# A change to a kernel

A Trainium2 kernel in raw Bass. Each change is traced through the code before it is run; then its result is given, and at the end why.

## The inputs

From the reference program:

~~~python
D_MODEL = 1024
BATCH = 1
SEQ = 256
DEPTH = 2
GRID_W = 64
CTX_LEN = 256
Q_BLOCK = 128
ROPE_BASE = 10000.0
EPS = 1e-6
MLA_HEADS = 8
MLA_NOPE = 64
MLA_ROPE = 32
MLA_QK = MLA_NOPE + MLA_ROPE
MLA_V = 64
MLA_Q_RANK = 384
MLA_KV_RANK = 256
GQA_HEADS = 8
GQA_KV_HEADS = 2
GQA_GROUP = GQA_HEADS // GQA_KV_HEADS
GQA_DIM = 64
FOUR_GROUPS = 4
FOUR_GROUP_DIM = 128
FOUR_WIDTH = FOUR_GROUPS * FOUR_GROUP_DIM
D_FF = 2816
CONV_W = 3
N_BRANCH = 3
KV_COLS = MLA_KV_RANK + MLA_ROPE + 2 * GQA_KV_HEADS * GQA_DIM
Q_COLS = MLA_Q_RANK + GQA_HEADS * GQA_DIM
FOUR_START = KV_COLS + Q_COLS
GATE_START = FOUR_START + FOUR_WIDTH
IN_COLS = GATE_START + N_BRANCH * D_MODEL
N_MIXERS = 3
D_HEAD = 64
ROT_DIM = D_HEAD // 4
ROPE_THETA = 500000.0
PLE_DIM = 256
RMS_EPS = 1e-6
NEG_INF = -1e30
N_NORMS = 8
A_PAIRS = ((128, 1), (512, 4), (2048, 16))
A_HEADS = 8
A_BLOCK = 64
B_HEADS = 16
B_KV_HEADS = 4
B_RADIUS = 128
B_BLOCK = 128
C_HEADS = 16
NA_ROWS = 8
NA_COLS = 16
NA_QC = 16
def setup_inputs(seed=0):
    out = dict(first_inputs(seed))
    for name, value in second_inputs(seed + 1).items():
        if name != "x":
            out[name + "_2"] = value
    return out
def setup_inputs(seed=0):
    import zlib
    import numpy as np
    out = dict(_drawn_inputs(seed))
    spreads = {}
    factors = {'g_norm1': 8.0,
     'g_norm2': 5.304,
     'g_cq': 8.0,
     'g_ckv': 8.0,
     'g_qn_mla': 8.0,
     'g_kn_mla': 8.0,
     'g_qn_gqa': 8.0,
     'g_kn_gqa': 8.0,
     'conv_b': 6.952,
     'b_sink_2': 8.0,
     'norm_g_2': 8.0}
    for name, (base, spread) in spreads.items():
        noise = np.random.default_rng([zlib.crc32(name.encode()), seed]).standard_normal(out[name].shape)
        drawn = base * np.exp(spread * noise) if base else spread * noise
        out[name] = __import__('jax').numpy.asarray(drawn.astype(out[name].dtype))
    for name, factor in factors.items():
        out[name] = (out[name] * factor).astype(out[name].dtype)
    return out
~~~

## The kernel

This version passes the check below. Parts that the changes do not touch are left out, as marked.

~~~python
from contextlib import ExitStack
import itertools
import numpy as np
import concourse.bass as bass
from concourse import mybir
F32 = mybir.dt.float32
F32R = mybir.dt.float32r
ALU = mybir.AluOpType
ACT = mybir.ActivationFunctionType
AX_X = mybir.AxisListType.X
P = 128
T = 256
NT = T // P
# ... lines 14 to 18 left out
T_COS = T // 2 + 1
# ... lines 20 to 22 left out
GQA_H, GQA_KV, DH = 8, 2, 64
FG, FD = 4, 128
# ... lines 25 to 36 left out
A_G, A_H = 3, 8
A_PAIRS = ((128, 1), (512, 4), (2048, 16))
B_H, B_KV = 16, 4
# ... lines 40 to 43 left out
SK, SN = 2, 512
TURN_LAG, VALUE_LAG = 3, 4
# ... lines 46 to 49 left out
CTX, LAT = 0, 1
# ... lines 51 to 76 left out
MOD_SLOTS, MOD_W = 4, 32
# ... lines 78 to 80 left out
    def __init__(self, kind, counts, before, l=None, s=None, which=None, splits=None, full=None, kc=None, units=None,
                 w=None, conv=None, name=None, heads=None, chunks=None, part=None, j=None, half=None, dup=None, wide=None, blocks=None, pad=None, mod=None):
# ... lines 83 to 85 left out
        self.j, self.half, self.dup, self.wide, self.blocks, self.pad, self.mod = j, half, dup, wide, blocks, pad, mod
# ... lines 87 to 94 left out
    def attend(name, heads, blocks, s, mod=None):
# ... lines 96 to 184 left out
    stages, before = [], dict.fromkeys(COUNTS, 0)
    for kind, counts, args in out:
        stages.append(Stage(kind, counts, before, **args))
        before = {k: before[k] + counts[k] for k in COUNTS}
# ... lines 189 to 193 left out
def turn_banks(st, s):
    per = st.blocks * 2 * P // SN
    return [st.tk + per * s + j for j in range(per)]
# ... lines 197 to 211 left out
    if st.kind not in ("gates", "up") or st.units < 2 * PAIRS:
# ... lines 213 to 218 left out
def rounds(st, j, i, h, ring, lead=0):
    per = len(slot_shapes(st.kc))
    return i * (PAIRS * per // ring) + ((st.n + lead + j * per + h) // ring + 1)
def over_units(eng, st, body, chain=None, steps=0):
# ... lines 223 to 240 left out
def at(x, n=1):
    return slice(x, x + n) if isinstance(x, int) else bass.ds(x, n)
def wait_count(eng, sem, value):
    if not isinstance(value, int) or value > 0:
        eng.wait_ge(sem, value)
# ... lines 246 to 253 left out
        self.eng, self.sem, self.n, self.extra = eng, sem, 0, 0
# ... lines 255 to 260 left out
def build(nc, dram, out):
    with ExitStack() as ctx:
        def sem(name):
            return ctx.enter_context(nc.semaphore(name))
# ... lines 265 to 281 left out
        rden = sb("rden", [P, 16])
# ... lines 283 to 312 left out
        sizes = [("qkv", NT * C_GATE), ("qT", MLA_H * T), ("qgT", GQA_H // 2 * T), ("gT", 24 * T), ("kT", MLA_H * 2 * T),
                 ("kgT", GQA_KV * 2 * T), ("v", 2 * NT * MLA_H * MLA_V), ("vg", 2 * NT * GQA_KV * DH)]
        o1, n1 = offsets(sizes)
        W_A, W_B = 3 * A_G * A_H * DH, (B_H + 2 * B_KV) * DH
        sizes = [("qkv", NT * W_A), ("qT", 12 * T), ("kT", 12 * T), ("sm", 4 * 513), ("mask", N_MASK + N_ORDER), ("pT", DEPTH * 2 * T)]
        o2, n2 = offsets(sizes)
        (qkv1, qT1, qgT, gT, kT1, kgT, v1, vg, oThi1, oTlo1, fThi1, fTlo1,
         qkvA, qkvB, kdupB, sgate, sgained, qT2, kT2, sm, mask, order, pT, phi, plo, oThi2, oTlo2, fThi2, fTlo2) = region(max(n1, n2), [
             ("b1_qkv", 0, [P, NT, C_GATE], F32),
             ("b1_qT", o1["qT"], [P, MLA_H, T], F32),
             ("b1_qgT", o1["qgT"], [P, GQA_H // 2, T], F32),
             ("b1_gT", o1["gT"], [P, 24, T], F32),
             ("b1_kT", o1["kT"], [P, MLA_H, 2 * T], F32),
             ("b1_kgT", o1["kgT"], [P, GQA_KV, 2 * T], F32),
             ("b1_v", o1["v"], [P, 2 * NT, MLA_H, MLA_V], F32),
             ("b1_vg", o1["vg"], [P, 2 * NT, GQA_KV, DH], F32),
# ... lines 329 to 334 left out
             ("b2_kdup", 8192, [P, NT, B_KV, 2, DH], F32),
# ... lines 336 to 354 left out
        kdup1 = sil.reshape([P, 2 * T])[:, :].rearrange("p (t k e d) -> p t k e d", t=NT, e=2, d=DH)
# ... lines 356 to 361 left out
        ident = const("ident", P)
# ... lines 363 to 370 left out
        G0 = [ctx.enter_context(nc.psum_tensor(f"G{b}", [P, SN], F32)) for b in range(2)]
        S = ctx.enter_context(nc.psum_tensor("S", [P, 4 * SN], F32))
        TB = [ctx.enter_context(nc.psum_tensor(f"TB{b}", [P, SN], F32)) for b in range(2)]
# ... lines 374 to 401 left out
        rs_ready = sem("rs_ready")
        rows_ready = sem("rows_ready")
        s_done = sem("s_done")
        max_done = sem("max_done")
        exp_done = sem("exp_done")
        latent_turned = sem("latent_turned")
        latent_keys = sem("latent_keys")
        latent_queries = sem("latent_queries")
        rden_ready = sem("rden_ready")
        rden_spread = sem("rden_spread")
        four_sums = sem("four_sums")
        four_hi = sem("four_hi")
        gate_diag = sem("gate_diag")
        final_rows = sem("final_rows")
        conv_mid = sem("conv_mid")
        conv_done = sem("conv_done")
        silu_done = sem("silu_done")
        ffn_done = sem("ffn_done")
# ... lines 420 to 443 left out
        pair_done = sem("pair_done")
        pair_free = sem("pair_free")
# ... lines 446 to 468 left out
        mods = [st for st in STAGES if st.mod]
        mod_base = {st: sum(z.mod[2] for z in mods[:n]) for n, st in enumerate(mods)}
        def mod_source(st, i):
            l, first, count, _ = st.mod
# ... lines 473 to 487 left out
        def value_bank(st, p):
            return G0[0] if st.mod else G0[p % 2]
        def lead_steps(st, n):
            last = max(st.mod[3])
# ... lines 492 to 524 left out
        def split_weights(st, j, i, k, on_slot, which=None):
# ... lines 526 to 533 left out
        def over_chunks(eng, st, split, before, between, after, chain=None, steps=0):
# ... lines 535 to 548 left out
        def loaded(n):
            if not isinstance(n, int):
                return slice(0, SK), slice(0, SN)
# ... lines 552 to 559 left out
            return slice(0, shapes[h]), slice(0, width)
# ... lines 561 to 586 left out
        def pick(q, outs):
            srcs = [TB[q % 2][0:dst.shape[0], n * T:(n + 1) * T] for n, (dst, _, _) in enumerate(outs)]
            return [(src, dst, sc, bi) for src, (dst, sc, bi) in zip(srcs, outs)]
        def turned(st):
# ... lines 591 to 593 left out
            elif st.kind == "gqat":
                keys = slice(st.s * T, (st.s + 1) * T)
                outs = [(kgT[:, g, keys], None, None) for g in range(GQA_KV)]
                if st.full:
                    outs += [(qgT[:, c, :], None, None) for c in range(GQA_H // 2)]
            elif st.kind == "mlat" and not st.full:
                keys = slice(st.s * T, (st.s + 1) * T)
# ... lines 601 to 604 left out
        def prob_banks(st, s):
            to = probT[s // 2 % 2]
            nb, t = st.blocks, s % 2
            per = SN // P
            return [(q, [(TB[q % 2][:, :].rearrange("p (c n) -> p c n", c=per),
                          to[:, n * per:(n + 1) * per, t * P:(t + 1) * P], None, None)])
                    for n, q in enumerate(turn_banks(st, s))]
        def before(st, kind):
            return [z for z in STAGES[:STAGES.index(st)] if z.kind == kind][-1]
        def parts_of(st):
            if st.kind != "ctrans":
                return {}
            return {q: (2 * n, 2 * n + len(parts)) for n, (q, parts) in enumerate(turned(st))}
# ... lines 618 to 624 left out
        def _(sp):
# ... lines 626 to 715 left out
        def _(pe):
            def mod_unit(st, i):
                g = mod_base[st] + i
                pe.wait_ge(mod_full[g % 2], 16 * MOD_SLOTS * SK * (g // 2 + 1))
                for c in range(SK):
                    for z in range(MOD_SLOTS):
                        mm = pe.matmul(G0[1][z * MOD_W:(z + 1) * MOD_W - 2 * i, :], silz[:, z * SK + c, 2 * i:MOD_W],
                                       modw[:, g % 2 * MOD_SLOTS + z, c, :], start=i == 0 and c == 0,
                                       stop=i == st.mod[2] - 1 and c == SK - 1, skip_group_check=True)
                mm.then_inc(mod_used, 1)
            def mod_fold(st):
                pe.wait_ge(mod_copied, mods.index(st) + 1)
                n = 2 * st.mod[2]
                for q in range(SN // P):
                    mm = pe.matmul(G0[1][:, q * n:(q + 1) * n], modsum[:, q * P:(q + 1) * P], fold[:, MOD_W // 2 - n:],
                                   start=True, stop=True, skip_group_check=True)
                mm.then_inc(mod_folded, 1)
            def turn_rows(st, n):
# ... lines 734 to 737 left out
                for c in range(2):
                    c0 = (2 * n + c) * P
                    for t in range(NT):
                        mm = pe.matmul(turned_banks(st)[n][:, c * T + t * P:c * T + (t + 1) * P], resid[st.s][:, t, c0:c0 + P],
                                       diag2[:, t, :], start=True, stop=True, skip_group_check=True)
                mm.then_inc(turned_done, 2)
            def turn_sum(st):
                wait_count(pe, rows_ready, st.rr - 2 * NT)
                for t in range(NT):
                    for q in (0, 2, 1, 3):
                        mm = pe.matmul(half_turned(st, q)[:, t * P:(t + 1) * P], resid[LAT][:, t, q * P:(q + 1) * P], ident,
                                       start=t == 0 and q < 2, stop=False, is_transpose=True, skip_group_check=True)
                mm.then_inc(old_turned, 1)
                for t in range(NT):
                    pe.wait_ge(factor_diag, NT * seams.index(st) + t + 1)
                    for q in (0, 2, 1, 3):
                        mm = pe.matmul(half_turned(st, q)[:, t * P:(t + 1) * P], seam_rows(st)[:, t, q * P:(q + 1) * P], diag2[:, t, :],
                                       start=False, stop=True, skip_group_check=True)
                        if t == NT - 1 and q >= 2:
                            mm.then_inc(turned_done, 2)
            def turn_half(st, hf):
# ... lines 759 to 761 left out
                for t in range(NT):
                    pe.wait_ge(rows_ready, st.rr - 2 * NT + hf * NT + t + 1 - (hf and st in seams))
                    for q in (0, 2, 1, 3):
                        c = hf * KD // 2 + q
                        tr = pe.transpose(half_turned(st, c)[:, t * P:(t + 1) * P], resid[LAT][:, t, c * P:(c + 1) * P], ident)
                        if t == NT - 1 and q >= 2:
                            tr.then_inc(turned_done, 2)
            def turn_by_row(st):
                for b in range(2):
                    wait_count(pe, bank_free[b], st.u + 2 - PAIRS)
                for t in range(NT):
                    pe.wait_ge(diag_done, NT * st.ng + t + 1)
                    for c in range(KD):
                        mm = pe.matmul(turned_banks(st)[c // 2][:, c % 2 * T + t * P:c % 2 * T + (t + 1) * P],
                                       resid[st.s][:, t, c * P:(c + 1) * P], diag2[:, t, :], start=True, stop=True, skip_group_check=True)
                        if t == NT - 1 and c % 2:
                            mm.then_inc(turned_done, 2)
            def product(st, hi, lo, fm, inner_unit=None):
# ... lines 780 to 788 left out
                def passes(b, j, r, kc, c0, n, first, last, fresh, pieces):
                    out_ = acc(st, j, b)
                    if not fm:
                        rows_ = slice(b * P, (b + 1) * P)
                        for c in range(kc):
                            w_hi, w_lo = whi[:, r, c, 0:n], wlo[:, r, c, 0:n]
                            h_hi, h_lo = hi[:, c0 + c, rows_], lo[:, c0 + c, rows_]
                            for z, (x, w) in enumerate(((h_hi, w_hi), (h_hi, w_lo), (h_lo, w_hi))):
# ... lines 797 to 800 left out
                                mm = pe.matmul(out_[:, 0:n], x, w, start=first and c == 0 and z == 0,
                                               stop=last and c == kc - 1 and z == 2, skip_group_check=True)
                        return mm
                    for m in range(2):
                        w0 = m * (SN // 2) + b * P if st.kind == "up" else (2 * b + m) * P
                        for c in range(kc):
# ... lines 807 to 811 left out
                            for z, (w, x) in enumerate(terms):
# ... lines 813 to 817 left out
                                if (m * kc + c) * 3 + z in pieces:
                                    for cols_ in (slice(0, PIECE), slice(PIECE, T)):
                                        mm = pe.matmul(o[:, cols_], w, x[:, cols_], start=False, stop=False, skip_group_check=True)
                                    continue
                                mm = pe.matmul(o, w, x, start=first and c == 0 and m == 0 and z == 0,
                                               stop=last and c == kc - 1 and z == len(terms) - 1, skip_group_check=True)
                    return mm
                def unit(k, j, i):
# ... lines 826 to 853 left out
                    if isinstance(k, int) and k == 0 and by_residue(st):
                        pe.wait_ge(rs_ready, st.rq)
                        pe.wait_ge(ld_mask, 48)
                        for to in range(NT):
                            for t in range(NT):
                                mm = pe.matmul(TB[0][:, to:to + 1], order[:, t, to, :], rs[:, t, 1:2], start=t == 0, stop=t == NT - 1)
                        mm.then_inc(order_done, 1)
# ... lines 861 to 867 left out
            def transposes(q, blocks, parts=P):
# ... lines 869 to 871 left out
                for n, blk in enumerate(blocks):
                    tr = pe.transpose(TB[b][0:parts, n * P:(n + 1) * P], blk, ident)
                tr.then_inc(tr_done[b], 1)
            def turn_heads(st, n0, n1):
                src, w = (qkvB, 0) if st.dup else (qkvA, A_G * A_H * DH)
# ... lines 877 to 887 left out
            def attention(st):
                pairs_ = head_pairs(st)
                nb, n = st.blocks, 2 * len(pairs_)
                heads2 = before(st, "qkt") if st.name != "own" else None
                def scores(s):
                    name, c, _ = pairs_[s // 2]
                    rows_q = slice(s % 2 * P, (s % 2 + 1) * P)
                    parts = []
                    for j in range(2):
                        lo = slice(j * DH, (j + 1) * DH)
                        if name == "mla":
                            h = 2 * c + j
                            parts.append([(qT1[0:QK, h, rows_q], kT1[0:QK, h, 0:nb * P])])
                        elif name == "gqa":
                            parts.append([(qgT[lo, c, rows_q], kgT[lo, 2 * c // (GQA_H // GQA_KV), 0:nb * P])])
                        elif name == "b":
                            parts.append([(qT2[lo, c, rows_q], kT2[lo, 2 * c // (B_H // B_KV), :])])
                        else:
                            parts.append([(qT2[lo, g * A_H // 2 + c, rows_q],
                                           kT2[lo, g * A_H // 2 + c, rows_q if g else slice(0, T)]) for g in range(A_G)])
# ... lines 908 to 910 left out
                    for both in zip(*parts):
                        for j, (q, k) in enumerate(both):
                            w = k.shape[-1]
                            mm = pe.matmul(S[:, at_[j]:at_[j] + w], q, k, start=True, stop=True, skip_group_check=True)
                            at_[j] += w
                    mm.then_inc(s_done, 1)
                def turn(s):
                    blocks = [prob[:, s % 3, j, c * P:(c + 1) * P] for j in range(2) for c in range(nb)]
                    banks = turn_banks(st, s)
# ... lines 920 to 956 stand in the diff
                    pe.wait_ge(latent_queries, count)
                branches = STAGES[STAGES.index(st) + 1]
                mlat = before(st, "mlat") if st.name == "own" else None
                wait_units(pe, bank_free, st.u)
                for s in range(n + VALUE_LAG):
                    if mlat and s < 2:
# ... lines 963 to 967 left out
                    if mlat and s == TURN_LAG:
                        latent_pair(3)
                    if heads2 and s in (2, 4):
                        ready = heads2.counts["tk"] if s == 4 else 2 if heads2.dup else 2 * A_G
                        wait_transposed(pe, tr_free, heads2.tk + ready)
                    if s < n:
                        scores(s)
                    if heads2 and s < 4:
                        turn_heads(heads2, *TURNED[heads2.dup][s:s + 2])
                    if TURN_LAG <= s < n + TURN_LAG:
                        turn(s - TURN_LAG)
                    if st.mod and s in st.mod[3]:
# ... lines 980 to 987 stand in the diff
            for st in STAGES:
                if st.kind == "mod":
                    for i in range(st.mod[2]):
                        mod_unit(st, i)
                        if i == 1:
                            for n in range(KD // 2):
# ... lines 994 to 1021 left out
                elif st.kind == "gqat":
                    transposes(st.tk, [kdup1[:, t, g].rearrange("p e d -> p (e d)") for g in range(GQA_KV) for t in range(NT)])
# ... lines 1024 to 1027 left out
                elif st.kind == "four1":
                    for b in range(2):
                        c0 = C_F + (2 * st.part + b) * FD
                        wait_count(pe, bank_free[b], st.u + 1 - PAIRS)
                        for t in range(NT):
                            mm = pe.matmul(acc(st, 0, b)[:, 0:T], qkv1[:, t, c0:c0 + FD], dft_t[:, t, :], start=t == 0, stop=t == NT - 1)
                        mm.then_inc(extra_done[b], 1)
                elif st.kind == "four2":
                    for g in range(FG):
                        b = g % 2
                        wait_count(pe, bank_free[b], st.u + g // 2 + 1 - PAIRS)
                        pe.matmul(acc(st, g // 2, b)[:, 0:T_COS], const("cd", FD), spectrum[g][:, 0:T_COS], start=True, stop=True,
                                  skip_group_check=True)
                        pe.matmul(acc(st, g // 2, b)[:, T_COS:T], const("sd", FD), spectrum[g][:, T_COS:], start=True, stop=True,
                                  skip_group_check=True).then_inc(extra_done[b], 1)
                elif st.kind == "mlat" and st.full:
# ... lines 1044 to 1046 left out
                    for n, bank_ in enumerate(latent_banks(st)):
# ... lines 1048 to 1050 left out
                        for z, (h, t) in enumerate(itertools.product((h0, h0 + 1), range(NT))):
                            tr = pe.transpose(bank_[0:QK, z * P:(z + 1) * P], src[:, t, h * QK:(h + 1) * QK], ident)
# ... lines 1053 to 1064 left out
                elif st.kind == "br":
                    if st.part == 0 and first_branch(before(st, "attn"), MLA_H + GQA_H) is not None:
# ... lines 1067 to 1085 left out
        def _(act):
# ... lines 1087 to 1118 left out
            def evac(q, parts):
                act.wait_ge(tr_done[0], q // 2 + 1)
                for src, dst, scale, bias in parts:
                    if scale is None:
                        ins = act.copy(dst, src)
                    elif bias is None:
                        ins = act.activation(dst, src, ACT.Copy, scale=scale)
                    else:
                        ins = act.activation(dst, src, ACT.Identity, scale=scale, bias=bias)
                ins.then_inc(tr_free[0], 1)
# ... lines 1129 to 1144 left out
            act.wait_ge(mod_used, mods[0].mod[2])
            for n in range(LEAD - 1):
                hi_part(act, n, n, n // RAW + 1, n // SPLIT + 1)
            for st in STAGES:
# ... lines 1149 to 1156 left out
                for q, parts in turned(st)[:TURNED[st.dup][0] if st.kind == "qkt" else None]:
                    if q % 2 == 0:
                        evac(q, parts)
                        if st.kind == "qkt" and q == st.tk:
                            act.activation(warm[:, :], ident[:, 0:1], ACT.Exp)
# ... lines 1162 to 1202 left out
                elif st.kind == "gates":
# ... lines 1204 to 1211 left out
                    def scaled_rows(prep):
                        for t in range(NT):
                            act.wait_ge(rs_ready, prep.rq + t + 1)
                            act.copy(vg[:, prep.s * NT + t], qkv1[:, t, C_VG:C_CQ].rearrange("p (k d) -> p k d", d=DH))
                            for z, (c0, n) in enumerate(((0, KV_RANK), (C_CQ, Q_RANK))):
                                c = slice(c0, c0 + n)
# ... lines 1218 to 1247 left out
                elif st.kind == "attn":
                    if st.name == "own":
                        act.activation(warm[:, :], ident[:, 0:1], ACT.Exp)
                    pairs_ = head_pairs(st)
                    width, n = st.blocks * P, 2 * len(pairs_)
                    scale = 1.0 if st.name == "own" else DH ** -0.5
                    heads2 = before(st, "qkt") if st.name != "own" else None
                    hi = operand(st)[0]
                    pair0 = st.a // 2
                    def spread(p):
                        act.wait_ge(pair_done, pair0 + p + 1)
                        act.copy(osum[:, 2 + p % 2, :], value_bank(st, p)[:, T:2 * T]).then_inc(rden_spread, 1)
                    def sums_hi(p):
                        act.wait_ge(pair_free, pair0 + p + 1)
                        act.copy(hi[:, pairs_[p][2], :], osum[:, p % 2, :]).then_inc(opnd_hi, 1)
                    for s in range(n + VALUE_LAG + 4):
                        g = st.a + s
                        if st.mod and s >= VALUE_LAG + 2 and s % 2 == 0 and s < n + VALUE_LAG + 2:
                            spread((s - VALUE_LAG - 2) // 2)
                        if heads2 and s < 4:
# ... lines 1268 to 1273 stand in the diff
                                for q in turn_banks(st, s - 3):
                                    act.wait_ge(tr_done[q % 2], q // 2 + 1)
                            for j in range(2):
                                if st.name == "own":
                                    s0 = (2 * (s % 2) + j) * SN
                                    src, dst = S[:, s0:s0 + width], prob[:, s % 3, j, 0:width]
                                else:
                                    w = width + (st.name == "b")
# ... lines 1282 to 1294 stand in the diff
                            for h in [h for h, step_ in enumerate(lead_steps(st, n)) if step_ == s]:
                                act.wait_ge(mod_used, mod_base[st] + st.mod[2])
                                hi_part(act, st.n + h, st.n + h, (st.n + h) // RAW + 1, (st.n + h) // SPLIT + 1)
                        elif s >= VALUE_LAG + 2 and s % 2 == 0:
                            p = (s - VALUE_LAG - 2) // 2
                            if p < len(pairs_):
                                spread(p)
                            if p:
                                sums_hi(p - 1)
                elif st.kind == "gate_rows":
                    act.wait_ge(extra_done[0], st.x + 1)
                    act.copy(gtB[:, 0:SN], acc(st, 0, 0)).then_inc(bank_free[0], 1)
                elif st.kind == "up" and st.conv:
                    def middle(k, j, i):
                        for b in range(2):
                            v = k * 2 + (st.v + b)
# ... lines 1311 to 1340 left out
                elif st.kind == "qkv":
                    rows_out = qkvA if st.w[0] == "a_wqkv_2" else qkvB
# ... lines 1343 to 1378 left out
                elif st.kind == "wo1":
                    def half_squares(k, b):
                        act.wait_ge(half_ready, 4 * wo1s.index(st) + 2 * k + b + 1)
                        c = slice(k * SN, (k + 1) * SN)
# ... lines 1383 to 1402 left out
        def _(dve):
# ... lines 1404 to 1425 left out
            def evac(q, parts):
                dve.wait_ge(tr_done[1], q // 2 + 1)
                for src, dst, scale, bias in parts:
                    if scale is None:
                        ins = dve.tensor_copy(dst, src)
                    elif bias is None:
                        ins = dve.tensor_scalar(dst, src, scale, None, ALU.mult)
                    else:
                        ins = dve.tensor_scalar(dst, src, scale, bias, ALU.mult, ALU.add)
                ins.then_inc(tr_free[1], 1)
# ... lines 1436 to 1438 left out
            def over_heads(ap, h):
                return ap.unsqueeze(1).to_broadcast([P, h, ap.shape[-1]])
            def per_head(ap, d):
                return ap.unsqueeze(2).to_broadcast([P, ap.shape[-1], d])
            def gate_matrix(st):
                g = modT[:, st.l, st.part * KD:(st.part + 1) * KD, st.s].unsqueeze(2).to_broadcast([P, KD, P])
                dve.tensor_tensor(diag[st.part].rearrange("p (k n) -> p k n", k=KD), over_heads(ident, KD), g, ALU.mult)\
# ... lines 1446 to 1451 left out
            def rope(src, dst, tab, t, h, tmpa, tmpb):
                cos, sin, half = rope_tab[tab]
                n = h * 2 * half
                def both(a):
                    return a[:, t * half:(t + 1) * half].unsqueeze(1).unsqueeze(1).to_broadcast([P, h, 2, half])
                x4 = src.rearrange("p h (e d) -> p h e d", e=2)
                a4, b4 = (z[:, 0:n].rearrange("p (h e d) -> p h e d", e=2, h=h) for z in (tmpa, tmpb))
                step(dve.tensor_tensor(a4, x4, both(cos), ALU.mult))
                link(dve.tensor_tensor(b4, x4, both(sin), ALU.mult))
# ... lines 1461 to 1467 left out
            def prep_rows(st):
# ... lines 1469 to 1471 left out
                for t in range(NT):
# ... lines 1473 to 1480 left out
                    head_squares(q1[:, t, C_KG:C_VG], GQA_KV, DH, ms[:, t, 2:4], scratch)
                    w = 4
                    if st.full:
                        head_squares(q1[:, t, C_QG:C_F], GQA_H, DH, ms[:, t, 4:12], scratch)
# ... lines 1485 to 1494 left out
                for t in range(NT):
                    dve.wait_ge(rs_ready, st.rq + t + 1)
                    if st not in shared:
                        link(dve.tensor_copy(vg[:, st.s * NT + t], q1[:, t, C_VG:C_CQ].rearrange("p (k d) -> p k d", d=DH)))
# ... lines 1499 to 1503 left out
                    groups = [(C_KG, GQA_KV, 2, "kg")] + ([(C_QG, GQA_H, 4, "qg")] if st.full else [])
                    for c0, h, m, gain in groups:
                        x3 = q1[:, t, c0:c0 + h * DH].rearrange("p (h d) -> p h d", h=h)
# ... lines 1507 to 1590 left out
            def half_row(post, t, hf):
                st = STAGES[STAGES.index(post) - 1]
                dve.wait_ge(bank_free[t], st.u + hf + 1)
                c = slice(hf * SN, (hf + 1) * SN)
                y, x = sgained if post.j == 7 else ybuf, resid[LAT][:, t, c]
                dve.scalar_tensor_tensor(x, y[:, t, c], rs[:, t, 0:1], x, ALU.mult, ALU.add).then_inc(rows_ready, 1)
            def factor(post, t):
                dve.wait_ge(rs_ready, post.rq + t + 1)
                dve.tensor_scalar(diag2[:, t, :], ident, rs[:, t, 0:1], None, ALU.mult).then_inc(factor_diag, 1)
# ... lines 1600 to 1607 left out
            def row_diag(st, t):
                dve.wait_ge(rs_ready, st.rq + t + 1)
                dve.tensor_scalar(diag2[:, t, :], ident, rs[:, t, 0:1], None, ALU.mult).then_inc(diag_done, 1)
# ... lines 1611 to 1623 left out
            sinks = rows[:, ROWS["sink"]:ROWS["sink"] + B_H]
            link(dve.tensor_scalar(sinks, sinks, float(DH) ** 0.5, None, ALU.mult))
            for l in range(DEPTH):
                for name, d in (("qn", QK), ("qg", DH)):
# ... lines 1628 to 1630 left out
            link(dve.tensor_reduce(fold, ident.rearrange("p (z c) -> p c z", c=MOD_W)[:, MOD_W // 2:, :], AX_X, ALU.add))
            def mod_copy(st):
                dve.wait_ge(mod_used, mod_base[st] + st.mod[2])
# ... lines 1634 to 1636 left out
            def mod_columns(st, free):
                l, first, count, _ = st.mod
# ... lines 1639 to 1642 left out
                bias = col(f"bmod{l}", first * per, count * per).rearrange("p (i q) -> p q i", q=per).unsqueeze(3)\
                    .to_broadcast([P, per, count, 2])
# ... lines 1645 to 1648 left out
                g = col(f"g{which + 1}{l}", 0, KD).unsqueeze(2).to_broadcast([P, KD, 2])
                dve.scalar_tensor_tensor(amul[:, l, which], sc, 1.0, g, ALU.add, ALU.mult).then_inc(mod_done, 1)
            for st in STAGES:
# ... lines 1652 to 1678 left out
                for q, parts in turned(st) if st.kind != "qkt" else turned(st)[1:TURNED[0][0] * (1 - st.dup)]:
                    if q % 2 == 1:
                        evac(q, parts)
# ... lines 1682 to 1684 left out
                if st.kind == "norm2":
# ... lines 1686 to 1713 left out
                    if st.wide:
                        for t in range(NT):
                            dve.wait_ge(rs_ready, st.rq + t + 1)
                            dve.tensor_scalar(diag2[:, t, :], ident, rs[:, t, 1:2], None, ALU.mult).then_inc(diag_done, 1)
                elif st.kind == "mod":
# ... lines 1719 to 1726 left out
                elif st.kind == "in":
# ... lines 1728 to 1735 left out
                    if st.part in (0, 2):
# ... lines 1737 to 1744 left out
                        for _ in work:
# ... lines 1746 to 1758 left out
                elif st.kind == "gates":
# ... lines 1760 to 1764 left out
                    for _ in rows_work:
# ... lines 1766 to 1780 left out
                elif st.kind == "attn":
                    pairs_ = head_pairs(st)
                    width, n = st.blocks * P, 2 * len(pairs_)
                    banks_ = S.reshape([P, 4, SN])
                    heads2 = before(st, "qkt") if st.name != "own" else None
                    if st.name == "a":
                        dve.wait_ge(ld_mask, 48)
                    pair0 = st.a // 2
                    def weighted(p):
                        out_, o, r = osum[:, p % 2, :], value_bank(st, p)[:, 0:T], osum[:, 2 + p % 2, :]
                        if st.name == "a":
                            out_, o, r = by_token(out_), by_class(o), by_class(r)
                        dve.wait_ge(rden_spread, pair0 + p + 1)
                        if p >= 2:
# ... lines 1795 to 1802 stand in the diff
                            dve.wait_ge(s_done, g + 1)
                            if st.name == "own":
                                dve.tensor_reduce(nmx[:, m:m + 2], banks_[:, 2 * (s % 2):2 * (s % 2) + 2, 0:width], AX_X, ALU.max,
                                                  negate=True).then_inc(max_done, 1)
                            else:
                                if s >= 2:
                                    dve.wait_ge(exp_done, 2 * (g - 1))
                                m0, c = 0 if st.name == "a" else A_KEYS, pairs_[s // 2][1]
# ... lines 1811 to 1818 left out
                                dve.tensor_scalar(nmx[:, m:m + 2], nmx[:, m:m + 2], -float(DH) ** -0.5, None, ALU.mult).then_inc(max_done, 1)
                        if heads2 and s < 4:
                            for q, parts in turned(heads2)[slice(*TURNED[heads2.dup][s:s + 2])]:
                                if q % 2 == 1:
                                    evac(q, parts)
                        if 2 <= s < n + 2:
                            g = st.a + s - 2
                            m = slice(g % 8 * 2, g % 8 * 2 + 2)
                            dve.wait_ge(exp_done, 2 * g + 2)
                            dve.reciprocal(rden[:, m], den[:, m]).then_inc(rden_ready, 1)
                        if TURN_LAG <= s < n + TURN_LAG:
                            for q, parts in prob_banks(st, s - TURN_LAG):
                                if q % 2 == 1:
                                    p = (s - TURN_LAG) // 2
# ... lines 1833 to 1838 stand in the diff
                            mod_copy(st)
                        if st.mod:
                            for h in [h for h, step_ in enumerate(lead_steps(st, n)) if step_ == s]:
                                lo_part(dve, st.n + h, st.n + h, None, None)
                    if st.mod:
                        mod_columns(st, 1 + st.pad)
                        dve.wait_ge(mod_done, mods.index(st) + 1)
                    dve.wait_ge(pair_free, pair0 + len(pairs_))
                    dve.tensor_copy(ssq[:, 0, 3:4], mhalf[:, 0:1]).then_inc(bank_free[0], 1 + st.pad)
                    if not st.mod:
# ... lines 1849 to 1898 left out
                elif st.kind == "up" and st.conv:
                    gate_matrix(gates[[z.u > st.u for z in gates].index(True)])
                    def taps(k, j, b):
                        v = k * 2 + (st.v + b)
                        def tap(a, w):
                            n = k * 2 + (b + a * NF)
                            lo = slice(0, T - 1)
                            hi = slice(1, T)
# ... lines 1907 to 1926 left out
                elif st.kind == "up":
                    def times(k, j, i):
                        if isinstance(k, int) and k == 0:
                            dve.wait_ge(rsb_ready, wides.index(st) + 1)
                        for b in range(2):
                            bank(st, b, k)
                            dve.tensor_tensor(av[:, b], acc(st, j, b).rearrange("p (a t) -> p a t", a=2),
                                              rsB[:, :].unsqueeze(1).to_broadcast([P, 2, T]), ALU.mult).then_inc(bank_free[b], 1)
# ... lines 1935 to 1940 left out
                elif st.kind == "qkv":
                    rows_out = qkvA if st.w[0] == "a_wqkv_2" else qkvB
# ... lines 1943 to 1951 left out
                    def lo_and_rope(k, j, i):
                        left = 2 * (k > 0) if rope2.dup else 4 * (k >= 2 * A_G)
# ... lines 1954 to 1964 left out
                    if rope2.dup:
                        evac(*turned(STAGES[STAGES.index(rope2) + 1])[1])
                    for _ in work:
# ... lines 1968 to 1987 left out
                elif st.kind == "pgate":
                    def gate_gain(k, j, i):
                        if k == 0:
                            dve.wait_ge(gain_loaded, 16 * (st.pn + 1))
                        for b in range(2):
                            c = slice(k * SN, (k + 1) * SN)
# ... lines 1994 to 1996 left out
                elif st.kind == "pproj":
                    def embed(k, j, i):
                        for b in range(2):
                            bank(st, b, k)
                            c = slice(k * SN, (k + 1) * SN)
                            dve.tensor_tensor(ybuf[:, b, c], acc(st, j, b), sgate[:, b, c], ALU.mult).then_inc(embedded, 1)
                        for b in range(2):
                            c = slice(k * SN, (k + 1) * SN)
# ... lines 2005 to 2027 left out
        def _(pool):
# ... lines 2029 to 2097 left out
def tables():
# ... lines 2099 to 2117 left out
    parts = [np.eye(P), tiles(np.concatenate([ct[:, :T_COS], s_t[:, 1:T_COS - 1]], 1)), cd, sd, tiles(cm), tiles(sm_), tiles(cg), tiles(sg),
# ... lines 2119 to 2160 left out
~~~

## The check

Each version is built for the chip and then run in the instruction-level simulator with its race detector on. The run must end, and the outputs must be finite and agree with the reference within bounds. A version can fail by a data race, a semaphore race, a deadlock, NaN or inf, wrong values, a read of memory that it has not written, or a refusal by the build. The simulator fills memory that was never written with NaN and refuses most reads of bytes that still belong to an earlier tile.

## Change 1, to the kernel above

~~~diff
--- before.py
+++ after.py
@@ -920,37 +920,36 @@
                     for z, q in enumerate(banks):
                         pe.wait_ge(exp_done, 2 * (st.a + s) + (2 if len(banks) == 1 else z + 1))
                         transposes(q, blocks[z * SN // P:(z + 1) * SN // P])
-                def values(s):
-                    name, c, _ = pairs_[s // 2]
-                    t, p = s % 2, s // 2
+                def values(p):
+                    name, c, _ = pairs_[p]
                     G, turned_ = value_bank(st, p), probT[p % 2]
-                    for q in turn_banks(st, s):
+                    for q in turn_banks(st, 2 * p) + turn_banks(st, 2 * p + 1):
                         pe.wait_ge(tr_free[q % 2], q // 2 + 1)
-                    pe.wait_ge(rden_ready, st.a + s + 1)
-                    if t == 0:
-                        wait_count(pe, pair_free, st.a // 2 + p - (0 if st.mod else 1))
-                    rows_q = slice(t * P, (t + 1) * P)
-                    m = (st.a + s) % 8 * 2
-                    for j in range(2):
-                        pe.matmul(G[j * DH:(j + 1) * DH, T + t * P:T + (t + 1) * P],
-                                  rden[:, m + j:m + j + 1].to_broadcast([P, DH]), ident, start=True, stop=True, skip_group_check=True)
+                    pe.wait_ge(rden_ready, st.a + 2 * p + 2)
+                    wait_count(pe, pair_free, st.a // 2 + p - (0 if st.mod else 1))
+                    for t in range(NT):
+                        m = (st.a + 2 * p + t) % 8 * 2
+                        for j in range(2):
+                            pe.matmul(G[j * DH:(j + 1) * DH, T + t * P:T + (t + 1) * P], rden[:, m + j:m + j + 1].to_broadcast([P, DH]),
+                                      ident, start=True, stop=True, skip_group_check=True)
                     for z in range(nb):
-                        for j in range(2):
-                            h = 2 * c + j
-                            if name == "mla":
-                                v = v1[:, z, h, :]
-                            elif name == "gqa":
-                                v = vg[:, z, h // (GQA_H // GQA_KV), :]
-                            elif name == "b":
-                                v0 = (B_H + B_KV + h // (B_H // B_KV)) * DH
-                                v = qkvB[:, z, v0:v0 + DH]
-                            else:
-                                v0 = (2 * A_G * A_H + max(0, z - 1) * A_H + h) * DH
-                                v = qkvA[:, z if z < NT else t, v0:v0 + DH]
-                            mm = pe.matmul(G[j * DH:(j + 1) * DH, rows_q], v, turned_[:, j * nb + z, rows_q],
-                                           start=z == 0, stop=z == nb - 1, skip_group_check=True)
-                    if t == 1:
-                        mm.then_inc(pair_done, 1)
+                        both = slice(0, T)
+                        for rows_q in [both] if name != "a" or z < NT else [slice(t * P, (t + 1) * P) for t in range(NT)]:
+                            for j in range(2):
+                                h = 2 * c + j
+                                if name == "mla":
+                                    v = v1[:, z, h, :]
+                                elif name == "gqa":
+                                    v = vg[:, z, h // (GQA_H // GQA_KV), :]
+                                elif name == "b":
+                                    v0 = (B_H + B_KV + h // (B_H // B_KV)) * DH
+                                    v = qkvB[:, z, v0:v0 + DH]
+                                else:
+                                    v0 = (2 * A_G * A_H + max(0, z - 1) * A_H + h) * DH
+                                    v = qkvA[:, z if z < NT else rows_q.start // P, v0:v0 + DH]
+                                mm = pe.matmul(G[j * DH:(j + 1) * DH, rows_q], v, turned_[:, j * nb + z, rows_q],
+                                               start=z == 0, stop=z == nb - 1, skip_group_check=True)
+                    mm.then_inc(pair_done, 1)
                 def latent_pair(m):
                     count = 4 * latents.index(mlat) + m + 1
                     pe.wait_ge(latent_keys, count)
@@ -980,8 +979,8 @@
                         mod_unit(st, st.mod[3].index(s))
                     if st.mod and s == first_branch(st, n):
                         product(branches, oThi1, oTlo1, True, 0)
-                    if s >= VALUE_LAG:
-                        values(s - VALUE_LAG)
+                    if s > VALUE_LAG and (s - VALUE_LAG) % 2:
+                        values((s - VALUE_LAG) // 2)
                 if st.mod:
                     mod_fold(st)
             pe.wait_ge(silz_done, 2)
@@ -1268,6 +1267,13 @@
                             for q, parts in turned(heads2)[slice(*TURNED[heads2.dup][s:s + 2])]:
                                 if q % 2 == 0:
                                     evac(q, parts)
+                        if TURN_LAG <= s < n + TURN_LAG:
+                            for q, parts in prob_banks(st, s - TURN_LAG):
+                                if q % 2 == 0:
+                                    p = (s - TURN_LAG) // 2
+                                    if p >= 2:
+                                        act.wait_ge(pair_done, pair0 + p - 1)
+                                    evac(q, parts)
                         if s < n:
                             act.wait_ge(max_done, g + 1)
                             if s >= 3:
@@ -1282,13 +1288,6 @@
                                     src, dst = sm[:, s % 2, j, 0:w], prob[:, s % 3, j, 0:w]
                                 act.activation(dst, src, ACT.Exp, scale=scale, bias=nmx[:, g % 4 * 2 + j:g % 4 * 2 + j + 1],
                                                accum_out=den[:, g % 8 * 2 + j:g % 8 * 2 + j + 1]).then_inc(exp_done, 1)
-                        if TURN_LAG <= s < n + TURN_LAG:
-                            for q, parts in prob_banks(st, s - TURN_LAG):
-                                if q % 2 == 0:
-                                    p = (s - TURN_LAG) // 2
-                                    if p >= 2:
-                                        act.wait_ge(pair_done, pair0 + p - 1)
-                                    evac(q, parts)
                         if st.mod:
                             if VALUE_LAG + 2 < s < n + VALUE_LAG + 2 and s % 2 == 1:
                                 sums_hi((s - VALUE_LAG - 3) // 2)
@@ -1795,8 +1794,6 @@
                             dve.wait_ge(opnd_lo, st.sa + p - 1)
                         dve.tensor_tensor(out_, o, r, ALU.mult).then_inc(pair_free, 1)
                     for s in range(n + VALUE_LAG + 2):
-                        if st.mod and s >= VALUE_LAG + 2 and s % 2 == 0:
-                            weighted((s - VALUE_LAG - 2) // 2)
                         if s < n:
                             g = st.a + s
                             m = g % 4 * 2
@@ -1833,6 +1830,8 @@
                                     if p >= 2:
                                         dve.wait_ge(pair_done, pair0 + p - 1)
                                     evac(q, parts)
+                        if st.mod and s >= VALUE_LAG + 2 and s % 2 == 0:
+                            weighted((s - VALUE_LAG - 2) // 2)
                         if not st.mod and s >= VALUE_LAG + 3 and s % 2 == 1:
                             weighted((s - VALUE_LAG - 3) // 2)
                         if st.mod and s == n + VALUE_LAG - 1:
~~~

### Trace

1. The hunks in order.
 - PE `values`: takes a pair `p` instead of a step `s`. It touches banks `value_bank` (G0), `probT[p % 2]`, `rden` slots and semaphores `tr_free`, `rden_ready`, `pair_free`, `pair_done`. Value matmuls are 256 columns wide, except for name "a" with z >= 2, which keeps two 128-column halves.
 - PE loop: `values` runs on steps with `(s - VALUE_LAG) % 2` set.
 - ACT: the even-bank `evac` of `prob_banks` moves in front of the `Exp` of the same step (two hunks).
 - DVE: `weighted` for `st.mod` moves from the start of a step to after reciprocal and evac (two hunks).

2. Trip counts. VALUE_LAG = 4 and the loop is `range(n + VALUE_LAG)`. With n = 8 the steps are 0..11; calls fall on s = 5, 7, 9, 11 and give p = 0, 1, 2, 3. In general s = 2p+5, and the last step n+3 gives p = n/2 - 1. All pairs run once, and `pair_done` still rises once per pair. The old second half (t = 1) also ran at step 2p+5, so the completing matmul keeps its step.

3. Which inputs does pair p need? `for q in turn_banks(st, 2 * p) + turn_banks(st, 2 * p + 1)` waits on both steps' evacuations. With two banks per step and p = 0, these are tk..tk+3, each parity waited to its own `q // 2 + 1`. With one bank per step they are tk and tk+1, one per parity. `rden_ready >= st.a + 2p + 2` covers both reciprocals. No `probT` block or `rden` slot is read before its producer has signalled.

4. Is the accumulation sound in one bank? G has columns 0..255 for sums and 256..511 for spread reciprocals; j = 0 writes partitions 0-63 and j = 1 writes 64-127, so the quadrants are distinct. The Trainium skill's PSUM page says that `first_mm` clears the bits of the whole bank over the written quadrants, not the data. The four spread matmuls come first, each complete in itself. Then z = 0 with `start=z == 0` covers all of 0..255 at once, for each j, and sets those bits. Later z add. No second start falls inside the pair, and the spread data is left alone. The operation is closed by z = 0 always taking `[both]`, since 0 < NT.

5. Name "a": z = 0, 1 use `v0` with `max(0, z-1)` = 0 and rows `qkvA[:, z]`, the same for both query halves, so merging t is legitimate. For z >= 2 the old row was `t`, because scores for g > 0 take keys `rows_q`. The new code goes through halves with `rows_q.start // P`, which is 0 or 1, hence t. These halves use start False onto bits set by z = 0. For mla, gqa and b, `v` never depended on t. The moving slice `turned_[:, j * nb + z, 0:256]` is the full last dimension, filled by two evacuations at `t * P:(t + 1) * P`. A 256-column fp32 output is within the 512 limit, and `acc(st, 0, b)[:, 0:T]` products already have that shape.

6. Can G be overwritten while it is read? With `st.mod` only G0[0] is used and the wait is `pair_free >= pair0 + p`, hence `weighted(p-1)` is finished; that waits on `rden_spread`, so ACT's `spread(p-1)` is finished too. Without mod, G0[p % 2] needs `weighted(p-2)`, and the wait is `pair0 + p - 1`. The wait stands before all writes of the pair, so both readers have left the bank. `mod_unit` writes G0[1] only, a different bank.

7. Slot reuse. `probT[p % 2]` is overwritten by pair p+2 after `pair_done >= pair0 + p + 1`, which `values(p)` raises with its last matmul; the TensorE page states that matmuls complete in program order. The `rden` slots of steps 2p and 2p+1 are rewritten by steps 2p+8 and 2p+9, in DVE steps 2p+10 and 2p+11. Each pair gives DVE at least one odd bank, so by DVE step 2p+8 it has waited for `values(p)`. `osum[:, 2 + p % 2]` in `spread(p)` follows `values(p)`, which followed `weighted(p-2)`. All ordered.

8. Does ACT's new order close a cycle? At ACT step s, `evac` of turn s-3 waits `tr_done[0]`. PE issues `turn(s-3)` in step s, after `scores(s)`. `turn(s-3)` needs `exp_done` of s-3, done three ACT steps earlier. The wait of `scores(s)` is in omitted lines; its S banks were last used at s-2, whose Exp belongs to an earlier ACT step. So `turn(s-3)` does not need Exp(s). First trip s = 3: `turn(0)` needs Exp(0); fine. Exp(s) already waited `tr_done` of s-3 for `prob[:, s % 3]`, and that wait is kept, so odd banks remain covered.

9. Middle trip, evac's second wait: at s = 2p+3 with p >= 2, `pair_done >= pair0 + p - 1` means `values(p-2)`, PE step 2p+1. Its inputs are evacuations at ACT and DVE step 2p or earlier, reciprocals by DVE step 2p-1, and for mod `weighted(p-3)` at DVE step 2p. All are earlier than step 2p+3. With p = 2, n = 8: ACT step 7 waits for `values(0)` of PE step 5. No cycle.

10. PE now does `turn(2p+2)` between the first half's former place and `values(p)`. That turn needs Exp(2p+2) and freed TB banks of turns 2p+1 or 2p, evacuated in steps up to 2p+4. None of these needs `values(p)`: the evacuations at step 2p+4 ask only for `values(p-2)`. Delay, not deadlock. The `product(branches, ...)` call stands before `values` as before, and completed pairs at a given step are the same as in step 2.

11. Mod `weighted(p)` at DVE step 2p+6 now comes after the evac of turn 2p+3. That needs PE step 2p+6, whose parts before `values` ask nothing of `weighted(p)` apart from a possible product. The operand for pair p is produced by `sums_hi(p)` on ACT step 2p+7, behind the evac of turn 2p+4 even before the change. A product needing pair p therefore already had to follow PE step 2p+7's turn, so the later `weighted` adds no new obstacle. `values(p+1)` at PE step 2p+7 waits for it, one step later. ACT's `spread(p)` at 2p+6 needs only `values(p)`.

12. The tail. The last `weighted` for mod is at s = n+4, inside `range(n + VALUE_LAG + 2)`; non-mod ends at n+5, also inside. `mod_copy` at s = n+3 is odd, so it never shares a step with mod `weighted`. `evac` ends at s = n+2 in both orders. After the DVE loop, `pair_free >= pair0 + len(pairs_)` is met. Heads: at ACT steps below 4 the `heads2` evacs still precede the probability evac, matching PE's `turn_heads` before `turn(0)` at s = 3, so `tr_free` counts stay in q order.

13. Weighing. The riskiest new access is the 256-wide value matmul into G0 with mixed halves for "a". It is closed by the z = 0 start over all columns and by `wait_count(pe, pair_free, ...)` ahead of the spread. The riskiest new ordering is the ACT evac before Exp, closed by `turn(s-3)` not needing Exp(s). Sum order per element is unchanged. The remaining doubt lies in omitted lines such as the waits inside `scores` and `transposes`. The forecast is a pass.

Verdict before the run: it passes the check (chance of passing: 92 in 100).

### Result

The version passed the check. It also gave the right result on a Trainium2 chip.

## Why change 1 passed

A near version failed with a data race:

~~~text
PsumBankConflict: PSUM bank conflict (core 0): Activation READ(G0) and the earlier PE WRITE(G0) both use PSUM bank 0, partitions 0-31, and nothing orders them: the earlier instruction is PE instruction #1045 and engine Activation is only synchronized with PE instructions through #1034.
Prior Instruction I-4405 :  PE Matmult out=[dt.float32@G0_set:[[512, 64], [1, 128]]] in=[dt.float32@probT0_set+256:[[2048, 128], [1, 128]], dt.float32@b1_v_set+512:[[2048, 128], [1, 64]]] start_tensor_calc=False stop_tensor_calc=True tile_size=(128, 64) tile_position=(0, 0) 
[cut]
~~~

From that version to this one (the hunks that bear on the fault; 5 others are left out):

~~~diff
--- before.py
+++ after.py
@@ -922,42 +921,34 @@
                         pe.wait_ge(exp_done, 2 * (st.a + s) + (2 if len(banks) == 1 else z + 1))
                         transposes(q, blocks[z * SN // P:(z + 1) * SN // P])
-                def factors(s):
-                    t, p = s % 2, s // 2
-                    G = value_bank(st, p)
-                    pe.wait_ge(rden_ready, st.a + s + 1)
-                    if t == 0:
-                        wait_count(pe, rden_spread, st.a // 2 + p - (0 if st.mod else 1))
-                    m = (st.a + s) % 8 * 2
-                    for j in range(2):
-                        mm = pe.matmul(G[j * DH:(j + 1) * DH, T + t * P:T + (t + 1) * P],
-                                       rden[:, m + j:m + j + 1].to_broadcast([P, DH]), ident, start=True, stop=True, skip_group_check=True)
-                    if t == 1:
-                        mm.then_inc(rden_turned, 1)
-                def values(s):
-                    name, c, _ = pairs_[s // 2]
-                    t, p = s % 2, s // 2
+                def values(p):
+                    name, c, _ = pairs_[p]
                     G, turned_ = value_bank(st, p), probT[p % 2]
-                    for q in turn_banks(st, s):
+                    for q in turn_banks(st, 2 * p) + turn_banks(st, 2 * p + 1):
                         pe.wait_ge(tr_free[q % 2], q // 2 + 1)
-                    if t == 0:
-                        wait_count(pe, pair_free, st.a // 2 + p - (0 if st.mod else 1))
-                    rows_q = slice(t * P, (t + 1) * P)
+                    pe.wait_ge(rden_ready, st.a + 2 * p + 2)
+                    wait_count(pe, pair_free, st.a // 2 + p - (0 if st.mod else 1))
+                    for t in range(NT):
+                        m = (st.a + 2 * p + t) % 8 * 2
+                        for j in range(2):
+                            pe.matmul(G[j * DH:(j + 1) * DH, T + t * P:T + (t + 1) * P], rden[:, m + j:m + j + 1].to_broadcast([P, DH]),
+                                      ident, start=True, stop=True, skip_group_check=True)
                     for z in range(nb):
-                        for j in range(2):
-                            h = 2 * c + j
-                            if name == "mla":
-                                v = v1[:, z, h, :]
-                            elif name == "gqa":
-                                v = vg[:, z, h // (GQA_H // GQA_KV), :]
-                            elif name == "b":
-                                v0 = (B_H + B_KV + h // (B_H // B_KV)) * DH
-                                v = qkvB[:, z, v0:v0 + DH]
-                            else:
-                                v0 = (2 * A_G * A_H + max(0, z - 1) * A_H + h) * DH
-                                v = qkvA[:, z if z < NT else t, v0:v0 + DH]
-                            mm = pe.matmul(G[j * DH:(j + 1) * DH, rows_q], v, turned_[:, j * nb + z, rows_q],
-                                           start=z == 0, stop=z == nb - 1, skip_group_check=True)
-                    if t == 1:
-                        mm.then_inc(pair_done, 1)
+                        both = slice(0, T)
+                        for rows_q in [both] if name != "a" or z < NT else [slice(t * P, (t + 1) * P) for t in range(NT)]:
+                            for j in range(2):
+                                h = 2 * c + j
+                                if name == "mla":
+                                    v = v1[:, z, h, :]
+                                elif name == "gqa":
+                                    v = vg[:, z, h // (GQA_H // GQA_KV), :]
+                                elif name == "b":
+                                    v0 = (B_H + B_KV + h // (B_H // B_KV)) * DH
+                                    v = qkvB[:, z, v0:v0 + DH]
+                                else:
+                                    v0 = (2 * A_G * A_H + max(0, z - 1) * A_H + h) * DH
+                                    v = qkvA[:, z if z < NT else rows_q.start // P, v0:v0 + DH]
+                                mm = pe.matmul(G[j * DH:(j + 1) * DH, rows_q], v, turned_[:, j * nb + z, rows_q],
+                                               start=z == 0, stop=z == nb - 1, skip_group_check=True)
+                    mm.then_inc(pair_done, 1)
                 def latent_pair(m):
                     count = 4 * latents.index(mlat) + m + 1
@@ -985,11 +976,10 @@
                     if TURN_LAG <= s < n + TURN_LAG:
                         turn(s - TURN_LAG)
-                        factors(s - TURN_LAG)
                     if st.mod and s in st.mod[3]:
                         mod_unit(st, st.mod[3].index(s))
                     if st.mod and s == first_branch(st, n):
                         product(branches, oThi1, oTlo1, True, 0)
-                    if s >= VALUE_LAG:
-                        values(s - VALUE_LAG)
+                    if s > VALUE_LAG and (s - VALUE_LAG) % 2:
+                        values((s - VALUE_LAG) // 2)
                 if st.mod:
                     mod_fold(st)
@@ -1265,7 +1255,5 @@
                     pair0 = st.a // 2
                     def spread(p):
-                        act.wait_ge(rden_turned, pair0 + p + 1)
-                        if p >= 2:
-                            act.wait_ge(pair_free, pair0 + p - 1)
+                        act.wait_ge(pair_done, pair0 + p + 1)
                         act.copy(osum[:, 2 + p % 2, :], value_bank(st, p)[:, T:2 * T]).then_inc(rden_spread, 1)
                     def sums_hi(p):
~~~

The easiest place to break is bank G0. Value sums occupy columns 0 to 255 and spread reciprocals 256 to 511, yet both share one bank and the same quadrants. The PSUM page of the Trainium skill gives the rule: a TensorE write and a ScalarE read of one bank × quadrant collide even on disjoint columns. So in this kernel, whose value matmuls do not wait for ACT's read, ACT may read the reciprocals only when the pair's value matmuls have ended.

The line that ensures this is `act.wait_ge(pair_done, pair0 + p + 1)` in `spread`; the last value matmul raises `pair_done`. Change 1 keeps it, still raised once per pair. In the other direction, `wait_count(pe, pair_free, ...)` stands ahead of the pair's first write, and `weighted` raises `pair_free` after waiting for `rden_spread`.

The near version wrote the reciprocals early in `factors`, raised `rden_turned`, and let `spread` wait on that instead. `values` then wrote the same bank unordered with the ACT read. The message shows it: `b1_v_set+512` is z = 1, head 0; `probT0_set+256` is j = 0, z = 1, first half; stop is set. This is pair 0's value matmul, PE #1045, while Activation was synchronized only through #1034, likely the last `factors` matmul.

The trace in hindsight. Steps 4, 6 and 11 decided it. Step 7's remark that `spread(p)` "follows `values(p)`", made for the `osum` slots, and step 11's that it "needs only `values(p)`" touch the near version's hazard; no step asked whether ACT could read G0 while the pair's value matmuls still wrote it, so that closure is thin. Step 4 is false where it says "No second start falls inside the pair": each j gets three starts, two from the spread matmuls and one at z = 0. The true fact is that no start follows z = 0. Steps 8 and 10 leaned on left-out lines, the waits in `scores` and `transposes`; the passing run settles those doubts for this version.

To carry over. When matmuls that share a PSUM bank are merged or moved, check that the other engine's read of any column of that bank waits for the last matmul before it into the same bank and quadrants, not just for the one that wrote the columns it reads, and that later matmuls there wait for the read.
